# Gated linear attention and HGRN mixing layer with convolutional gated feed-forward

A Trainium2 kernel in raw Bass, and a series of changes to it. Each change is traced through the code, then its result is given.

The kernel runs four mixing groups of 18 weight units each, then the out projection, a normalised feed-forward part with a three-tap convolution, and a final norm. Weight units pass through a ring of six slots; ScalarE makes the high part `w_hi`, VectorE makes the remainder `w_lo`, and TensorE adds three products per pair in `three`. The sums are held in the eight banks of `ps`, from which ScalarE and VectorE take them. From the out projection's sums VectorE builds `hres`, TensorE sums its squares into `ps[:, B_MISC]` and transposes `hres` into token order, and VectorE copies the transposed blocks into `hres_tok`. Each engine runs its own instruction stream, and counted semaphores such as `hres_made`, `ht_done`, `ht_made` and `rn2_step` order them.

## The inputs

The reference program's inputs, by name, type and shape:

~~~text
x: float32 [1, 512, 1024]
c: float32 [1, 1024]
w_ada: float32 [1, 1024, 6144]
b_ada: float32 [1, 6144]
norm_mix_w: float32 [1, 1024]
w_in: float32 [1, 1024, 9232]
w_gk2: float32 [1, 16, 512]
b_gk2: float32 [1, 512]
gla_norm_w: float32 [1, 256]
hgrn_lb: float32 [2, 1024]
hgrn_norm_w: float32 [1, 128]
w_out: float32 [1, 1024, 1024]
norm_ffn_w: float32 [1, 1024]
w_up: float32 [1, 1024, 5632]
conv_w: float32 [1, 3, 5632]
conv_b: float32 [1, 5632]
w_down: float32 [1, 2816, 1024]
final_norm_w: float32 [1024]
~~~

## The kernel

This version passes the check below. Parts that the changes do not touch are left out, as marked.

~~~python
from contextlib import ExitStack
import concourse.bass as bass
from concourse import mybir
F32 = mybir.dt.float32
F32R = mybir.dt.float32r
BF16 = mybir.dt.bfloat16
U32 = mybir.dt.uint32
ALU = mybir.AluOpType
ACT = mybir.ActivationFunctionType
P = 128
D = 1024
T = 512
KT = D // P
TT = T // P
CHUNK = 64
NCH = T // CHUNK
GROUPS = 4
D_FF = 2816
FT = D_FF // P
GLA_QK, GLA_V, LOWRANK = 512, 1024, 16
GLA_DV = GLA_V // GROUPS
HGRN_DV = 128
LOGIT_NORM = 16.0
SCALE2 = 1.0 / 128
EPS = 1e-6
GQ, GK, GV, GG = 0, GLA_QK, 2 * GLA_QK, 2 * GLA_QK + GLA_V
GLR = GG + GLA_V
HQ = GLR + LOWRANK
HF, HI, HG, MA, MB = (HQ + i * D for i in range(1, 6))
VALUES = [(GV, 256), (GV + P, 256), (HI, 256), (HI + P, 256)]
REST = [(HF, 256), (HF + P, 256), (GG, 256), (GG + P, 256), (MA, 256), (MA + P, 256),
        (HQ, 256), (HQ + P, 256), (HG, 256), (HG + P, 256), (MB, 256), (MB + P, 256)]
UNITS_FIRST = VALUES + [(GQ, P), (GK, P)] + REST
UNITS = [(GQ, P), (GK, P)] + VALUES + REST
NU = len(UNITS)
U_MIX = 0
U_OUT = U_MIX + GROUPS * NU
U_UP = U_OUT + KT
U_DOWN = U_UP + 2 * FT
U_END = U_DOWN + FT
RING, RAW = 6, 3
AHEAD = 4
LAST = 18
S_A, S_HQ, S_B = 8, 12, 14
N_ACT, N_DVE = 16, 10
B_PROJ, B_MISC, B_STATE, B_O = 0, 2, 4, 6
V_BANKS = (0, 1, 4, 5)
OUT_BANKS = (0, 1, 4, 5)
TAKE_AFTER = (0, 1, 3, 5)
MISC_Z = 2
MISC_T = (2, 2, 3)
MISC_S = (3, 3, 2)
O_B = (6, 7, 2, 3)
GROUP_STATES = 3 * 7
EARLY = 3 * P
M_LO = (7, 7, 8, 8, 8, 8, 9, 10)
V_BADA, V_NMIX, V_NFFN, V_CONVB, V_LB, V_BGK = 0, 48, 56, 64, 108, 124
V_TAP0, V_TAP1, V_TAP2 = 128, 172, 256
PIECES = KT // 2
SUMS_AFTER = {(0, 0): 1, (1, 2): 2, (3, 2): 3}
TURN_AFTER = {(0, 1): 1, (1, 3): 2, (3, 3): 3}
def slot(u):
    return u % RING
def raw_slot(u):
    return (u - AHEAD) % RAW
def raw_count(u):
    return (u - AHEAD) // RAW + 1
def act_count(n):
    return n + 1 if n < S_HQ else n - 1
def dve_count(n):
    return n - S_A + 1
# ... lines 72 to 81 left out
ADA_LOADS = {5: (0,), 6: (1,), 8: (2,), 9: (3,), 11: (4, 5), 15: (6,), 16: (7,)}
ADA_LOADS_FIRST = {8: (0,), 9: (1,), 10: (2,), 12: (3,), 14: (4,), 16: (5,), 17: (6,), 18: (7,)}
ADA_ROWS = (1, 2, 4, 5, 7, 8, 11, 15)
ADA_ROWS_FIRST = (5, 6, 7, 8, 11, 12, 13, 15)
HI_AT = {0: (2, 3, 4), 1: (5,), 3: (6,), 4: (7,), 6: (8, 9, 10), 7: (11,), 8: (12,), 9: (13,),
         12: (14, 15, 16), 13: (17,), 14: (18,), 15: (19,)}
HI_AT_FIRST = {1: (5,), 4: (6,), 5: (7, 8), 6: (9, 10), 7: (11,), 8: (12,), 9: (13,),
               12: (14, 15, 16), 13: (17,), 14: (18,), 15: (19,)}
def build(nc, x, c, w_ada, b_ada, norm_mix_w, w_in, w_gk2, b_gk2, gla_norm_w, hgrn_lb, hgrn_norm_w,
          w_out, norm_ffn_w, w_up, conv_w, conv_b, w_down, final_norm_w, out):
    ctx = ExitStack()
    with ctx:
        def sem(name):
            return ctx.enter_context(nc.semaphore(name))
        def sbuf(stack):
            def alloc(name, shape, dt=F32):
                return stack.enter_context(nc.sbuf_tensor(name, shape, dt))
            return alloc
# ... lines 100 to 179 left out
        gf_dram = nc.dram_tensor("gf_dram", [D], F32, kind="Internal").ap()
        xT_dram = nc.dram_tensor("xT_saved_dram", [P, KT, T], F32, kind="Internal").ap()
        ps = ctx.enter_context(nc.psum_tensor("ps", [P, 8, T], F32))
# ... lines 183 to 292 left out
        def unit_view(w):
            return w[0].rearrange("(k p) c -> p k c", p=P)
        win_v, wout_v, wup_v, wada_v = map(unit_view, (w_in, w_out, w_up, w_ada))
        wdown_v = w_down[0].rearrange("(f p) n -> f p n", p=P)
        def prod_wait(eng, g, n):
            m, gg = (n - 2, g) if n >= 2 else (n - 2 + NU, g - 1)
            if m < S_A:
                eng.wait_ge(taken_act, gg * N_ACT + act_count(m))
            else:
                eng.wait_ge(taken_dve, gg * N_DVE + dve_count(m))
        def gla_u(i):
            a = ((i // 2) % 2) * 2 * P
            return ps[:, B_STATE + i % 2 + 2 * (i // 4), a:a + 2 * P]
# ... lines 306 to 322 left out
            def load(u, src, free):
                if free is not None:
                    sp.wait_ge(lo_made, free)
                sp.dma_start(raw[:, raw_slot(u)], src).then_inc(raw_in[raw_slot(u)], 16)
# ... lines 327 to 392 left out
        def _(pool):
# ... lines 394 to 415 left out
            def times_q(g, h, q):
                s = h % 2
                pool.wait_ge(exp_made, g * 15 + 5 * h + 4)
                pool.tensor_tensor(qs[:, s], qs[:, s], q, ALU.mult).then_inc(qq_made, 1)
                pool.wait_ge(exp_made, g * 15 + 5 * h + 5)
                pool.tensor_tensor(qe[:, s], qe[:, s], q, ALU.mult).then_inc(qq_made, 1)
# ... lines 422 to 429 left out
            def both(g, t):
                pool.wait_ge(y_made, g * 3 * TT + TT + 2 * t + 2)
                pool.tensor_tensor(gate[:, t], gate[:, t], gate[:, TT + t], ALU.add).then_inc(summed, 1)
            def group(g, first):
                pool.wait_ge(taken_act, g * N_ACT + act_count(4 if first else 0))
# ... lines 435 to 460 left out
        def _(act):
            def split_hi(u, count, free):
                act.wait_ge(raw_in[raw_slot(u)], count)
                if free is not None:
                    act.wait_ge(proj_done, free)
                act.activation(w_hi[:, slot(u)].rearrange("p k c -> p (k c)"),
                               raw[:, raw_slot(u)].rearrange("p k c -> p (k c)"), ACT.Copy).then_inc(hi_made, 1)
            def split_hi_g(g, n):
                u = U_MIX + n
                first = isinstance(g, int) and g == 0
                split_hi(u, (g * (NU // RAW) + raw_count(u)) * 16,
                         None if first and n < RING else g * NU + freed(n, first))
            act.wait_ge(rows_zero, 1)
            def row(dst, src, n):
                act.dma_start(rows[dst % P:dst % P + n, dst // P, :], src).then_inc(rows_in, 16)
# ... lines 476 to 483 left out
            act.wait_ge(cols_made, 3)
            act.activation(cols[:, 62:63], one_c, ACT.Sigmoid).then_inc(start_act, 1)
            act.wait_ge(c_turned, 1)
            act.activation(c_act, ps[:, 1, 0:KT], ACT.Sigmoid).then_inc(start_act, 1)
            act.activation(cols[:, 61:62], one_c, ACT.Sqrt).then_inc(start_act, 1)
            for t in range(TT):
                act.wait_ge(x_in[t], 16)
# ... lines 491 to 498 left out
            act.wait_ge(start_dve, 3)
            act.activation(rst[:, :], rst[:, :], ACT.Sqrt).then_inc(start_act, 1)
            act.wait_ge(x_turned, 2 * TT - 1)
            act.activation(xT[:, 0:4, (TT - 1) * P:], ps[:, 4].rearrange("p (k c) -> p k c", c=P),
# ... lines 503 to 505 left out
            def ada0_take(i):
                act.wait_ge(ada0_summed, i + 1)
                act.wait_ge(ada0_turned, i)
                act.activation(ada_row[:], ps[:, 7, 0:P], ACT.Copy).then_inc(ada0_row_made, 1)
            def first_hi(i):
                act.wait_ge(w_first_in[i], 32)
                act.activation(w_hi[:, 0:4, 2 * i:2 * i + 2].rearrange("p u k c -> p k u c"),
                               w_first[:, 2 * i:2 * i + 2], ACT.Copy).then_inc(hi_made, 1)
            ada0_take(0)
            first_hi(0)
            for k in range(KT):
                act.wait_ge(xs_made, k + 1)
                act.activation(h_hi[:, k], xs[:, k % 2], ACT.Identity, bias=ada[:, k:k + 1]).then_inc(h_hi_made, 1)
                act.activation(h_full[:, k], xs[:, k % 2], ACT.Identity, bias=ada[:, k:k + 1]
                               ).then_inc(h_full_made, 1)
# ... lines 521 to 525 left out
            act.activation(lbt[:, 1:3].rearrange("p a k -> p (a k)"), lbt[:, 1:3].rearrange("p a k -> p (a k)"),
                           ACT.Exp).then_inc(start_act, 1)
            act.wait_ge(lr_done, 1)
            act.activation(lrT[:, :], ps[:, B_MISC], ACT.Copy).then_inc(lr_taken, 1)
            def exps(g, h, inv):
                s = h % 2
# ... lines 532 to 534 left out
                else:
                    act.wait_ge(o_done, g * 3)
                act.activation(kp[:, s], d_last[:, s], ACT.Exp, scale=-inv).then_inc(exp_made, 1)
                act.activation(decay[:, h], bcum[:, s, CHUNK - 1::CHUNK], ACT.Exp, scale=inv).then_inc(exp_made, 1)
                act.activation(ks[:, s], d_ref[:, s], ACT.Exp, scale=-inv).then_inc(exp_made, 1)
                act.activation(qs[:, s], d_ref[:, s], ACT.Exp, scale=inv).then_inc(exp_made, 1)
                act.activation(qe[:, s], bcum[:, s], ACT.Exp, scale=inv).then_inc(exp_made, 1)
            def softplus(g):
                act.wait_ge(z_made, g + 1)
                act.activation(lg[:, 1], lg[:, 0], ACT.Abs).then_inc(soft_step, 1)
                act.wait_ge(soft_step, g * 3 + 1)
                act.activation(lg[:, 1], lg[:, 1], ACT.Exp, scale=-1.0).then_inc(soft_step, 1)
                act.wait_ge(soft_step, g * 3 + 2)
                act.activation(lg[:, 1], lg[:, 1], ACT.Ln, bias=one_c).then_inc(soft_step, 1)
            def take_kT(g, h):
                act.wait_ge(turned, g * 3 + h + 1)
                act.wait_ge(u_done, g * 3 + (1 if h == 2 else 0))
                act.activation(kT[:, h % 2].rearrange("p t c -> p (t c)"), ps[:, MISC_T[h]], ACT.Copy
                               ).then_inc(kT_made, 1)
# ... lines 554 to 561 left out
            def hgrn_rms(g):
# ... lines 563 to 569 left out
                root(g, 1, TT, 3 * TT, HGRN_DV)
                act.activation(cols[:, 62:63], one_c, ACT.Sigmoid)
            def root(g, i, a, b, dv):
                act.wait_ge(sq_made, g * 12 + b)
                act.wait_ge(y_made, g * 12)
                act.activation(rn[:, a:b], rms[:, a:b], ACT.Ln, bias=eps_c, scale=SCALE2 / dv).then_inc(rms_made, 1)
                act.wait_ge(rms_made, g * 2 + i + 1)
                act.activation(rn[:, a:b], rn[:, a:b], ACT.Exp, scale=-0.5).then_inc(rn_made, 1)
            def take_merged(g):
                act.wait_ge(xT_out, 16)
                act.wait_ge(mt_done, g * TT + TT)
                for i in range(2):
                    act.activation(merged[:, bass.ds(g * 2 + i, 1), :].rearrange("p a t -> p (a t)"),
                                   ps[:, B_STATE + i], ACT.Copy).then_inc(merged_made, 1)
            def merged_hi_early():
                act.wait_ge(merged_made, 6)
                act.wait_ge(proj_done, U_OUT - 1)
                for k in range(6):
                    act.activation(h_hi[:, k, 0:EARLY], merged[:, k, 0:EARLY], ACT.Copy).then_inc(m_hi_made, 1)
            def merged_hi_late(a, b):
                act.wait_ge(proj_done, U_OUT)
                act.activation(h_hi[:, a:b, EARLY:T], merged[:, a:b, EARLY:T], ACT.Copy).then_inc(m_hi_made, 1)
            def group(g, first, last):
                v0 = 0 if first else 2
                q0 = 4 if first else 0
                for n in range(NU):
# ... lines 596 to 599 left out
                    if n == 8:
                        for i in range(2):
                            act.wait_ge(sig_made, g * 4 + i + 1)
                            act.activation(lg[:, i], lg[:, i], ACT.Ln, bias=lb[:, bass.ds(g * 2 + i, 1)],
                                           scale=omlb[:, bass.ds(g * 2 + i, 1)]).then_inc(ln_made, 1)
                        take_kT(g, 0)
                    if n == 10:
# ... lines 607 to 632 left out
                    elif n in (6, 7):
# ... lines 634 to 638 left out
                            act.wait_ge(kk_made, g * 6 + 2)
                        act.activation(lg[:, i], bank, ACT.Sigmoid).then_inc(sig_made, 1)
                        act.activation(key[:, i], bank, ACT.Sigmoid, scale=-1.0).then_inc(taken_act, 1)
                    elif S_HQ <= n < S_B:
                        act.wait_ge(qq_made, g * 6 + 2)
                        act.activation(qry[:, n - S_HQ], bank, ACT.Sigmoid).then_inc(sig_made, 1)
                    else:
                        j = n - S_A if n < S_HQ else n - S_B + TT
                        if last and n == NU - 1:
                            merged_hi_late(0, 2)
                        if not first or j >= 2:
                            act.wait_ge(gated, g * 2 * TT + j - 1)
                        act.activation(sg[:, j % 2], bank, ACT.Sigmoid).then_inc(taken_act, 1)
            group(0, True, False)
            with act.Fori(1, GROUPS - 1) as g:
                group(g, False, False)
            group(GROUPS - 1, False, True)
            merged_hi_late(2, 6)
            def split_u(u):
                split_hi(u, 16 * raw_count(u), u - 5)
            split_hi(U_OUT + 2, 16 * raw_count(U_OUT + 2), U_OUT)
            split_hi(U_OUT + 3, 16 * raw_count(U_OUT + 3), U_OUT)
            act.wait_ge(mt_done, GROUPS * TT)
            for k in (6, 7):
                act.activation(h_hi[:, k], ps[:, B_STATE + k - 6], ACT.Copy).then_inc(m_hi_made, 1)
            split_hi(U_OUT + 4, 16 * raw_count(U_OUT + 4), U_OUT)
            split_hi(U_OUT + 5, 16 * raw_count(U_OUT + 5), U_OUT)
            act.activation(cols[:, 62:63], one_c, ACT.Ln).then_inc(start_act, 1)
            for j in range(KT):
                act.wait_ge(hres_made, j + 1)
                if j >= 3:
                    act.wait_ge(sq2_summed, j - 2)
                act.activation(n_tmp[:, j % 2] if j else rn2[:], hres[:, j], ACT.Square).then_inc(sq2_made, 1)
                act.wait_ge(a_ffn_made, 1)
                act.activation(prod[:, KT + j], hres[:, j], ACT.Copy, scale=a_ffn[:, j:j + 1]).then_inc(ha_made, 1)
                if 1 <= j < KT - 1:
                    split_u(U_OUT + j + 5)
            act.wait_ge(ss2_done, 1)
            act.activation(rn2[:], ps[:, B_MISC], ACT.Ln, bias=eps_c, scale=1.0 / D).then_inc(rn2_step, 1)
            act.wait_ge(rn2_step, 1)
            act.activation(rn2[:], rn2[:], ACT.Exp, scale=-0.5).then_inc(rn2_step, 1)
            for k in range(KT):
                act.wait_ge(n_made, k + 1)
                act.activation(h_hi[:, k], n_tmp[:, k % 2], ACT.Identity, bias=ada[:, 24 + k:25 + k]
                               ).then_inc(n_hi_made, 1)
            split_u(U_UP + 4)
            split_u(U_UP + 5)
            def conv_unit(r, m):
                u = U_UP + m
                if not (isinstance(r, int) and m < 2):
                    split_hi(u + AHEAD, (r * 2 + raw_count(u + AHEAD)) * 16, r * 6 + u + AHEAD - 5)
                ch = r * 3 + (m // 2) + (m % 2) * FT
                act.wait_ge(proj_done, r * 6 + u + 1)
                act.activation(conv[:, m], ps[:, m], ACT.Identity, bias=vecs[:, bass.ds(ch + V_CONVB, 1)],
                               scale=vecs[:, bass.ds(ch + V_TAP2, 1)]).then_inc(conv_a, 1)
            def silu_unit(r, m):
                act.wait_ge(conv_made, r * 6 + m + 1)
                act.activation(conv[:, m], conv[:, m], ACT.Silu).then_inc(gate_made, 1)
            for m in range(6):
                conv_unit(0, m)
                if m % 2:
                    silu_unit(0, m - 1)
            with act.Fori(1, 7) as r:
                for m in range(6):
                    act.wait_ge(prod_made, r * 3 + m // 2 - 2)
                    conv_unit(r, m)
                    if m % 2:
                        silu_unit(r, m - 1)
            def prod_hi(r, f, free, dst=None):
                act.wait_ge(prod_made, r * 6 + f + 1)
                act.wait_ge(proj_done, free)
                act.activation(dst if dst is not None else h_hi[:, f % 6], prod[:, bass.ds(r * 6 + f, 1), :].rearrange("p a t -> p (a t)"),
                               ACT.Copy).then_inc(p_hi_made, 1)
            act.wait_ge(prod_made, 19)
            for m in range(2):
                u = U_UP + 42 + m
                split_hi(u + AHEAD, 16 * raw_count(u + AHEAD), u + AHEAD - 5)
                if m == 1:
                    prod_hi(0, 0, 0, p0_hi[:])
                act.wait_ge(proj_done, u + 1)
                ch = 21 + m * FT
                act.activation(conv[:, m], ps[:, m], ACT.Identity, bias=vecs[:, V_CONVB + ch:V_CONVB + ch + 1],
                               scale=vecs[:, V_TAP2 + ch:V_TAP2 + ch + 1]).then_inc(conv_a, 1)
            act.wait_ge(conv_made, 43)
            act.activation(conv[:, 0], conv[:, 0], ACT.Silu).then_inc(gate_made, 1)
            for f in range(1, AHEAD):
                prod_hi(0, f, U_DOWN)
            with act.Fori(0, 3) as r:
                for m in range(6):
                    u = U_DOWN + m + AHEAD
                    split_hi(u, (r * 2 + raw_count(u)) * 16, r * 6 + u - 5)
                    prod_hi(r, m + AHEAD, r * 6 + max(u - 5, U_DOWN))
            act.activation(cols[:, 62:63], one_c, ACT.Sqrt).then_inc(start_act, 1)
            for t in range(TT):
                for half in range(2):
# ... lines 734 to 736 left out
                act.wait_ge(frs_made, 2 * t + 2)
                act.activation(frs[:, t:t + 1], frs[:, t:t + 1], ACT.Sqrt, scale=float(D)).then_inc(fsq_made, 1)
                act.wait_ge(fsq_made, 3 * t + 3)
                if t < TT - 1:
                    act.wait_ge(fin_weighed, 2 * t + 2)
                    weighed = prod[:, 4 + 2 * t:6 + 2 * t].rearrange("p a b -> p (a b)")
                    act.activation(weighed, weighed, ACT.Copy, scale=frs[:, t:t + 1]
                                   ).then_inc(fin_made, 1)
                else:
                    act.wait_ge(fin_weighed, 2 * t + 1)
                    act.activation(prod[:, 4 + 2 * t], prod[:, 4 + 2 * t], ACT.Copy, scale=frs[:, t:t + 1]
                                   ).then_inc(fin_last_act, 1)
        @block.vector
        def _(dve):
            def split_lo(u, count):
                dve.wait_ge(hi_made, count)
                dve.tensor_tensor(w_lo[:, slot(u)].rearrange("p k c -> p (k c)"),
                                  raw[:, raw_slot(u)].rearrange("p k c -> p (k c)"),
                                  w_hi[:, slot(u)].rearrange("p k c -> p (k c)").bitcast(F32),
                                  ALU.subtract).then_inc(lo_made, 1)
            dve.memset(rows[:], 0.0).then_inc(rows_zero, 1)
            dve.memset(cols[:, 0:1], EPS).then_inc(cols_made, 1)
            dve.memset(cols[:, 1:2], 1.0).then_inc(cols_made, 1)
            dve.memset(qscale, float(SCALE2) ** 0.5).then_inc(cols_made, 1)
            dve.wait_ge(start_act, 2)
            dve.tensor_tensor(c_act, ps[:, 1, 0:KT], c_act, ALU.mult).then_inc(start_dve, 1)
            dve.wait_ge(start_dve, 1)
            dve.tensor_copy(c_rep[:], c_act.unsqueeze(2).to_broadcast([P, KT, 32])).then_inc(c_rep_made, 1)
            def ada0_finish(i):
                k0 = 2 * i
                def part(ap):
                    return ap.rearrange("p (a b) -> p a b", b=KT)[:, :, k0:k0 + 2]
                dve.wait_ge(ada0_turned, i + 1)
                dve.tensor_tensor(part(ada[:, 0:16]),
                                  ps[:, 3, 0:P].rearrange("p (a b c) -> p a b c", b=2, c=32)[:, :, :, 0],
                                  part(vecs[:, V_BADA:V_BADA + 16]), ALU.add).then_inc(ada0_made, 1)
                dve.wait_ge(ada0_made, 2 * i + 1)
                dve.scalar_tensor_tensor(out=a_mix[:, k0:k0 + 2], in0=ada[:, 8 + k0:10 + k0], scalar=1.0,
                                         in1=vecs[:, V_NMIX + k0:V_NMIX + k0 + 2],
                                         op0=ALU.add, op1=ALU.mult).then_inc(ada0_made, 1)
                dve.wait_ge(ada0_made, 2 * i + 2)
            def x_scaled(k):
                if k >= 2:
                    dve.wait_ge(h_full_made, k - 1)
                    dve.wait_ge(h_lo_made, k - 1)
                dve.scalar_tensor_tensor(out=xs[:, k % 2], in0=xT[:, k], scalar=a_mix[:, k:k + 1], in1=rb[:],
                                         op0=ALU.mult, op1=ALU.mult).then_inc(xs_made, 1)
            def h_rest(k):
                dve.wait_ge(h_hi_made, k + 1)
                dve.scalar_tensor_tensor(out=h_lo[:, k], in0=xs[:, k % 2], scalar=ada[:, k:k + 1],
                                         in1=h_hi[:, k].bitcast(F32), op0=ALU.add, op1=ALU.subtract
                                         ).then_inc(h_lo_made, 1)
            def first_lo(i):
                dve.wait_ge(hi_made, i + 1)
                part = w_hi[:, 0:4, 2 * i:2 * i + 2].rearrange("p u k c -> p k u c")
                dve.tensor_tensor(w_lo[:, 0:4, 2 * i:2 * i + 2].rearrange("p u k c -> p k u c"),
                                  w_first[:, 2 * i:2 * i + 2], part.bitcast(F32), ALU.subtract).then_inc(lo_made, 1)
            for t in range(TT):
                if t == TT - 1:
                    dve.wait_ge(start_act, 7)
                    dve.tensor_scalar(rst, ssq, 1.0 / D, EPS, ALU.mult, ALU.add).then_inc(start_dve, 1)
                    dve.wait_ge(start_dve, 2)
                    dve.reciprocal(rst, rst).then_inc(start_dve, 1)
                dve.wait_ge(x_turned, 2 * t + 2)
                dve.tensor_copy(xT[:, 4:8, t * P:(t + 1) * P], ps[:, 2 + (2 * t + 1) % 4].rearrange("p (k c) -> p k c", c=P)
# ... lines 802 to 831 left out
            dve.wait_ge(start_act, 9)
            dve.tensor_tensor(lbt[:, 3], lbt[:, 1], lbt[:, 2], ALU.add).then_inc(start_dve, 1)
            dve.wait_ge(start_dve, 7)
            dve.reciprocal(lbt[:, 4], lbt[:, 3]).then_inc(start_dve, 1)
            dve.wait_ge(start_dve, 8)
            dve.tensor_tensor(lb, lbt[:, 1], lbt[:, 4], ALU.mult).then_inc(start_dve, 1)
            dve.wait_ge(start_dve, 9)
            dve.tensor_scalar(omlb, lb, -1.0, 1.0, ALU.mult, ALU.add).then_inc(start_dve, 1)
            dve.wait_ge(gk2_in, 4 * 16)
            def decays(g, h, b):
# ... lines 842 to 845 left out
                src = lg[:, max(h - 1, 0)]
                dve.tensor_tensor_scan(bcum[:, b], scan_mask[:], src, 0.0, ALU.mult, ALU.add).then_inc(scan_made, 1)
                dve.wait_ge(scan_made, g * 3 + h + 1)
                for dst, at in ((d_last, CHUNK - 1), (d_ref, CHUNK // 2 - 1)):
# ... lines 850 to 863 left out
            def mask_scores(g, h):
                dve.wait_ge(scored, g * 3 + h + 1)
                dve.wait_ge(o_done, g * 3 + (1 if h == 2 else 0))
                dve.wait_ge(sT_made, g * 3 + h)
                dve.memset(cols[:, 63:64], 0.0)
                dve.copy_predicated(sT[:, h % 2], causal[:].bitcast(U32).unsqueeze(1).to_broadcast([P, TT, P]),
                                    ps[:, MISC_S[h]].rearrange("p (t i) -> p t i", i=P)).then_inc(sT_made, 1)
# ... lines 871 to 886 left out
            def silu(g, i):
                dve.wait_ge(sig_made, g * 4 + 2 + i + 1)
                dve.tensor_tensor(qry[:, i], ps[:, B_PROJ + (U_MIX + S_HQ + i) % 2], qry[:, i], ALU.mult
                                  ).then_inc(taken_dve, 1)
# ... lines 891 to 902 left out
            def gla_y(g, t):
                dve.wait_ge(rn_made, g * 2 + 1)
                dve.wait_ge(gated, g * 2 * TT + t + 1)
                dve.scalar_tensor_tensor(out=gate[:, t], in0=ps[:, B_O + t // 2, (t % 2) * 2 * P:(t % 2 + 1) * 2 * P],
                                         scalar=rn[:, t:t + 1], in1=gate[:, t], op0=ALU.mult, op1=ALU.mult
                                         ).then_inc(y_made, 1)
# ... lines 909 to 916 left out
            def ada_rows(g, m):
                dve.wait_ge(ada_in[m % 2], (g * 4 + m // 2 + 1) * 16)
                if m == 0:
                    dve.wait_ge(ada_summed, g)
                    ins = dve.tensor_scalar(ada_acc[:], ada_w[:, 0], c_act[:, 0:1], None, ALU.mult)
                else:
                    dve.wait_ge(ada_used, g * KT + m)
                    ins = dve.scalar_tensor_tensor(out=ada_acc[:], in0=ada_w[:, m % 2], scalar=c_act[:, m:m + 1],
                                                   in1=ada_acc[:], op0=ALU.mult, op1=ALU.add)
                ins.then_inc(ada_used, 1)
            def gla_z(g):
                dve.wait_ge(z_done, g + 1)
                dve.tensor_scalar(lg[:, 0], ps[:, MISC_Z], vecs[:, bass.ds(g + V_BGK, 1)], None, ALU.add
                                  ).then_inc(z_made, 1)
            def gla_decays(g):
                dve.wait_ge(soft_step, g * 3 + 3)
                dve.scalar_tensor_tensor(out=lg[:, 0], in0=lg[:, 0], scalar=0.0, in1=lg[:, 1],
                                         op0=ALU.min, op1=ALU.subtract).then_inc(la_made, 1)
                dve.wait_ge(la_made, g + 1)
                decays(g, 0, 0)
            def merged_lo_late(a, b, count):
                dve.wait_ge(m_hi_made, count)
                dve.tensor_tensor(h_lo[:, a:b, EARLY:T], merged[:, a:b, EARLY:T],
                                  h_hi[:, a:b, EARLY:T].bitcast(F32), ALU.subtract).then_inc(m_lo_made, 1)
            def group(g, first, last):
# ... lines 942 to 946 left out
                for n in range(NU):
# ... lines 948 to 962 left out
                    if first and n == 7:
                        dve.wait_ge(nw_in, 32)
                        for w_b in (gnw_b, hnw_b):
                            dve.tensor_scalar(w_b[:], w_b[:], qscale, None, ALU.mult).then_inc(nw_made, 1)
                        dve.wait_ge(nw_made, 2)
                    if n == (6 if first else 5):
# ... lines 969 to 984 left out
                    if n in rows_at:
                        ada_rows(g, rows_at.index(n))
                    if n == 17:
                        dve.wait_ge(ada_summed, g + 1)
                        dve.tensor_tensor(ada[:, bass.ds(g * 8 + 16, 8)], ps[:, B_STATE + 1, 3 * P:3 * P + 8],
                                          vecs[:, bass.ds(g * 8 + V_BADA + 16, 8)], ALU.add).then_inc(ada_made, 1)
                    if last and n == NU - 1:
                        for k in range(6):
                            dve.wait_ge(m_hi_made, k + 1)
                            dve.tensor_tensor(h_lo[:, k, 0:EARLY], merged[:, k, 0:EARLY],
                                              h_hi[:, k, 0:EARLY].bitcast(F32), ALU.subtract).then_inc(m_lo_made, 1)
                        merged_lo_late(0, 2, 7)
                    if S_HQ <= n < S_B:
                        silu(g, n - S_HQ)
                    elif n >= S_A:
                        weigh(g, n)
                    if n == 16:
                        for t in range(TT - 1):
                            hgrn_y(g, t)
            group(0, True, False)
            with dve.Fori(1, GROUPS - 1) as g:
                group(g, False, False)
            group(GROUPS - 1, False, True)
            merged_lo_late(2, 6, 8)
            hgrn_y(GROUPS - 1, TT - 1)
            split_lo(U_OUT + 2, U_OUT + 3)
            split_lo(U_OUT + 3, U_OUT + 4)
            for k in (6, 7):
                dve.wait_ge(m_hi_made, k + 3)
                dve.tensor_tensor(h_lo[:, k], ps[:, B_STATE + k - 6], h_hi[:, k].bitcast(F32), ALU.subtract
                                  ).then_inc(m_lo_made, 1)
            split_lo(U_OUT + 4, U_OUT + 5)
            split_lo(U_OUT + 5, U_OUT + 6)
            dve.wait_ge(ada_made, GROUPS)
            dve.scalar_tensor_tensor(out=a_ffn, in0=ada[:, 32:40], scalar=1.0, in1=vecs[:, V_NFFN:V_NFFN + 8],
                                     op0=ALU.add, op1=ALU.mult).then_inc(a_ffn_made, 1)
            dve.wait_ge(xT_back, 16)
            def take_token_major(t):
                dve.wait_ge(ht_done, t + 1)
                dve.tensor_copy(hres_tok[:, t].rearrange("p (a b) -> p a b", a=2),
                                ps[:, B_O - 2 * (t % 2):B_O - 2 * (t % 2) + 2]).then_inc(ht_made, 1)
            for j in range(KT):
                dve.wait_ge(proj_done, U_OUT + max(j, 1) + 1)
                dve.scalar_tensor_tensor(out=hres[:, j], in0=ps[:, OUT_BANKS[j % 4]],
                                         scalar=ada[:, 16 + j:17 + j], in1=hres[:, j],
                                         op0=ALU.mult, op1=ALU.add).then_inc(hres_made, 1)
                if j >= 2:
                    dve.wait_ge(sq2_made, j)
                    if j >= 3:
                        dve.wait_ge(sq2_summed, j - 2)
                    dve.tensor_tensor(rn2[:], rn2[:], n_tmp[:, (j - 1) % 2], ALU.add).then_inc(sq2_summed, 1)
                    split_lo(U_OUT + j + 4, U_OUT + j + 5)
            dve.wait_ge(rn2_step, 2)
            dve.wait_ge(ha_made, KT)
            def n_scaled(k):
                if k >= 2:
                    dve.wait_ge(n_lo_made, k - 1)
                dve.tensor_tensor(n_tmp[:, k % 2], prod[:, KT + k], rn2[:], ALU.mult).then_inc(n_made, 1)
            n_scaled(0)
            for k in range(KT):
                if k < KT - 1:
                    n_scaled(k + 1)
                dve.wait_ge(n_hi_made, k + 1)
                dve.scalar_tensor_tensor(out=h_lo[:, k], in0=n_tmp[:, k % 2], scalar=ada[:, 24 + k:25 + k],
                                         in1=h_hi[:, k].bitcast(F32), op0=ALU.add, op1=ALU.subtract
                                         ).then_inc(n_lo_made, 1)
                if k in TAKE_AFTER:
                    take_token_major(TAKE_AFTER.index(k))
            split_lo(U_UP + 4, U_UP + 5)
            split_lo(U_UP + 5, U_UP + 6)
            def taps(r, m, b, end):
                ch = r * 3 + (m // 2) + (m % 2) * FT if end is None else end + (m % 2) * FT
                dve.wait_ge(conv_a, r * 6 + b + 1)
                dve.scalar_tensor_tensor(out=conv[:, m, 1:T], in0=ps[:, m, 0:T - 1],
                                         scalar=vecs[:, bass.ds(ch + V_TAP1, 1)], in1=conv[:, m, 1:T],
                                         op0=ALU.mult, op1=ALU.add).then_inc(conv_b_, 1)
                dve.wait_ge(conv_b_, r * 6 + b + 1)
                dve.scalar_tensor_tensor(out=conv[:, m, 2:T], in0=ps[:, m, 0:T - 2],
                                         scalar=vecs[:, bass.ds(ch + V_TAP0, 1)], in1=conv[:, m, 2:T],
                                         op0=ALU.mult, op1=ALU.add).then_inc(conv_made, 1)
            def up_round(r, first):
                for m in range(6):
                    u = U_UP + m + AHEAD
                    if not (first and m < 2):
                        split_lo(u, r * 6 + u + 1)
                    taps(r, m, m, None)
            up_round(0, True)
            with dve.Fori(1, 7) as r:
                up_round(r, False)
            def prod_lo(r, f, lo=None, hi=None):
                dve.wait_ge(p_hi_made, r * 6 + f + 1)
                if lo is None:
                    lo, hi = h_lo[:, f % 6], h_hi[:, f % 6]
                dve.tensor_tensor(lo, prod[:, bass.ds(r * 6 + f, 1), :].rearrange("p a t -> p (a t)"),
                                  hi.bitcast(F32), ALU.subtract).then_inc(p_lo_made, 1)
            for m in range(2):
                u = U_UP + 42 + m + AHEAD
                split_lo(u, u + 1)
                if m == 1:
# ... lines 1084 to 1095 left out
            for t in range(TT):
                for half in range(2):
# ... lines 1098 to 1102 left out
                    dve.wait_ge(fin_step, i + 1)
                    dve.tensor_tensor(hres_tok[:, t, d], hres_tok[:, t, d], y, ALU.add).then_inc(fin_step, 1)
                    dve.wait_ge(fin_step, i + 2)
                    dve.tensor_tensor(prod[:, 4 + 2 * t + half], hres_tok[:, t, d], fw_b[:, d], ALU.mult
                                      ).then_inc(fin_weighed, 1)
                dve.wait_ge(fsq_made, 3 * t + 2)
                dve.tensor_scalar(frs[:, t:t + 1], fss[:, 2 * t:2 * t + 1], fss[:, 2 * t + 1:2 * t + 2], EPS * D,
                                  ALU.add, ALU.add).then_inc(frs_made, 1)
                dve.wait_ge(frs_made, 2 * t + 1)
                dve.reciprocal(frs[:, t:t + 1], frs[:, t:t + 1]).then_inc(frs_made, 1)
            dve.wait_ge(fin_weighed, 2 * TT)
            dve.wait_ge(fsq_made, 3 * TT)
            dve.tensor_scalar(prod[:, 5 + 2 * t], prod[:, 5 + 2 * t], frs[:, t:t + 1], None, ALU.mult
                              ).then_inc(fin_last_dve, 1)
        @block.tensor
        def _(pe):
            def three(dst, pairs, start=True, stop=True):
                n = len(pairs)
                for i, ((a_hi, a_lo), (b_hi, b_lo)) in enumerate(pairs):
                    pe.matmul(dst, a_hi, b_hi, start=start and i == 0, stop=False)
                    pe.matmul(dst, a_hi, b_lo, start=False, stop=False)
                    last = pe.matmul(dst, a_lo, b_hi, start=False, stop=stop and i == n - 1)
                return last
            def unit(u, bank):
                s = slot(u)
                return three(ps[:, bank], [((w_hi[:, s, k], w_lo[:, s, k]), (h_hi[:, k], h_lo[:, k]))
                                           for k in range(KT)])
# ... lines 1130 to 1154 left out
            def ada0_turn(i):
                pe.wait_ge(ada0_row_made, i + 1)
                pe.wait_ge(ada0_made, 2 * i)
                pe.transpose(ps[:, 3, 0:P], ada_row[:], ident[:]).then_inc(ada0_turned, 1)
# ... lines 1159 to 1167 left out
            def low_rank_part(half):
                for k in range(4 * half, 4 * half + 4):
                    pe.wait_ge(h_full_made, k + 1)
                    j = 32 * (k % 4)
                    last = pe.matmul(ps[j:j + 32, B_MISC], w_lr[:, k], h_full[:, k], start=half == 0, stop=half == 1)
                return last
# ... lines 1174 to 1193 left out
            def turn(g, h):
                pe.wait_ge(kk_made, g * 6 + 2 * h + 1)
                for t in range(TT):
                    last = pe.transpose(ps[:, MISC_T[h], t * P:(t + 1) * P], kp[:, h % 2, t * P:(t + 1) * P], ident[:])
                last.then_inc(turned, 1)
# ... lines 1199 to 1260 left out
            def low_rank(g):
                pe.wait_ge(gk2_made, g + 1)
                pe.wait_ge(lr_taken, 1)
                pe.wait_ge(sT_made, g * 3)
                pe.wait_ge(y_made, g * 12)
                pe.matmul(ps[:, MISC_Z], gk2_g[:], lrT[:], start=True, stop=True).then_inc(z_done, 1)
# ... lines 1267 to 1324 left out
                        last.then_inc(ada_summed, 1)
            group(0, True)
            with pe.Fori(1, GROUPS) as g:
                group(g, False)
            def interleaved(u0, banks, ready, counts, between):
                pe.wait_ge(lo_made, u0 + len(banks))
                for k in range(KT):
                    if k in (2, 4):
                        between(k)
                    pe.wait_ge(ready, counts[k])
                    for i, bank in enumerate(banks):
                        s = slot(u0 + i)
                        last = three(ps[:, bank], [((w_hi[:, s, k], w_lo[:, s, k]), (h_hi[:, k], h_lo[:, k]))],
                                     start=k == 0, stop=k == KT - 1)
                        if k == KT - 1:
                            last.then_inc(proj_done, 1)
            pe.wait_ge(taken_act, GROUPS * N_ACT)
            pe.wait_ge(taken_dve, GROUPS * N_DVE)
            interleaved(U_OUT, OUT_BANKS[:2], m_lo_made, M_LO, lambda k: merged_turn(GROUPS - 1) if k == 4 else None)
            for j in range(2, KT):
                pe.wait_ge(lo_made, U_OUT + j + 1)
                if j >= 4:
                    pe.wait_ge(hres_made, j - 3)
                unit(U_OUT + j, OUT_BANKS[j % 4]).then_inc(proj_done, 1)
            def token_major(t):
                if t == 0:
                    pe.wait_ge(y_made, 12 * GROUPS)
                if t == 1:
                    pe.wait_ge(hres_made, KT)
                if t >= 2:
                    pe.wait_ge(ht_made, t - 1)
                for k in range(KT):
                    last = pe.transpose(ps[:, B_O - 2 * (t % 2) + k // 4, (k % 4) * P:(k % 4 + 1) * P],
                                        hres[:, k, t * P:(t + 1) * P], ident[:])
                last.then_inc(ht_done, 1)
            pe.wait_ge(sq2_summed, KT - 2)
            pe.wait_ge(sT_made, 3 * GROUPS)
            pe.matmul(ps[:, B_MISC], ones[:], rn2[:], start=True, stop=False)
            pe.wait_ge(sq2_made, KT)
            pe.matmul(ps[:, B_MISC], ones[:], n_tmp[:, (KT - 1) % 2], start=False, stop=True).then_inc(ss2_done, 1)
            for t in range(2):
                token_major(t)
            def up_unit(r, m, b):
                pe.wait_ge(lo_made, r * 6 + U_UP + b + 1)
                return unit(U_UP + m, m)
            pe.wait_ge(rn2_step, 1)
            interleaved(U_UP, range(4), n_lo_made, range(1, KT + 1), lambda k: token_major(1 + k // 2))
            pe.wait_ge(ht_made, TT)
            for m in (4, 5):
                up_unit(0, m, m).then_inc(proj_done, 1)
            with pe.Fori(1, 7) as r:
                for m in range(6):
                    pe.wait_ge(conv_made, r * 6 + m - 5)
                    up_unit(r, m, m).then_inc(proj_done, 1)
            for m in range(2):
                pe.wait_ge(conv_made, 42 + m - 5)
                up_unit(0, m, 42 + m).then_inc(proj_done, 1)
            def down(a_hi, a_lo, u, t, half, start=False, stop=False):
                s = slot(u)
                tok = slice(t * P, (t + 1) * P)
                cols_ = slice(4 * half, 4 * half + 4)
                return three(ps[:, 2 * t + half].rearrange("p (a b) -> p a b", b=P),
                             [((a_hi[:, tok], a_lo[:, tok]),
                               (w_hi[:, s, cols_], w_lo[:, s, cols_]))], start=start, stop=stop)
            pe.wait_ge(ht_made, TT)
            pe.wait_ge(lo_made, U_DOWN + 1)
            pe.wait_ge(p_lo_made, 1)
            pe.wait_ge(conv_made, 42)
            for t in (3, 1, 2, 0):
                if t == 0:
                    pe.wait_ge(conv_made, 2 * FT)
                for half in range(2):
                    last = down(p0_hi, p0_lo, U_DOWN, t, half, start=True)
            last.then_inc(proj_done, 1)
            def down_unit(r, m):
                pe.wait_ge(lo_made, r * 6 + U_DOWN + m + 1)
                pe.wait_ge(p_lo_made, r * 6 + m + 1)
                for t in range(TT):
                    for half in range(2):
                        last = down(h_hi[:, m % 6], h_lo[:, m % 6], U_DOWN + m, t, half)
                last.then_inc(proj_done, 1)
# ... lines 1406 to 1417 left out
_INS = ["x", "c", "w_ada", "b_ada", "norm_mix_w", "w_in", "w_gk2", "b_gk2", "gla_norm_w", "hgrn_lb",
        "hgrn_norm_w", "w_out", "norm_ffn_w", "w_up", "conv_w", "conv_b", "w_down", "final_norm_w"]
def kernel(**inputs):
# ... lines 1421 to 1425 left out
    for name in _INS:
        a = np.ascontiguousarray(inputs[name])
        arrays[f"in_{name}_dram"] = a
        args.append(nc.dram_tensor(f"in_{name}_dram", a.shape, mybir.dt.from_np(a.dtype), kind="ExternalInput").ap())
    out = nc.dram_tensor("out_dram", (1, T, D), F32, kind="ExternalOutput").ap()
# ... lines 1431 to 1434 left out
~~~

## The check

Each version is built for the chip and then run in the instruction-level simulator with its race detector on. The run must end, and the outputs must be finite and agree with the reference within bounds. A version can fail by a data race (a PSUM bank conflict among them), a semaphore race, a deadlock, NaN or inf, wrong values, a read of memory that it has not written, or a refusal by the build. The simulator fills memory that was never written with NaN and refuses most reads of bytes that still belong to an earlier tile.

## Change 1, to the kernel above

~~~diff
--- before.py
+++ after.py
@@ -663,7 +663,6 @@
                 act.activation(h_hi[:, k], ps[:, B_STATE + k - 6], ACT.Copy).then_inc(m_hi_made, 1)
             split_hi(U_OUT + 4, 16 * raw_count(U_OUT + 4), U_OUT)
             split_hi(U_OUT + 5, 16 * raw_count(U_OUT + 5), U_OUT)
-            act.activation(cols[:, 62:63], one_c, ACT.Ln).then_inc(start_act, 1)
             for j in range(KT):
                 act.wait_ge(hres_made, j + 1)
                 if j >= 3:
@@ -674,9 +673,7 @@
                 if 1 <= j < KT - 1:
                     split_u(U_OUT + j + 5)
             act.wait_ge(ss2_done, 1)
-            act.activation(rn2[:], ps[:, B_MISC], ACT.Ln, bias=eps_c, scale=1.0 / D).then_inc(rn2_step, 1)
-            act.wait_ge(rn2_step, 1)
-            act.activation(rn2[:], rn2[:], ACT.Exp, scale=-0.5).then_inc(rn2_step, 1)
+            act.activation(rn2[:], ps[:, B_MISC], ACT.Sqrt, bias=eps_c, scale=1.0 / D).then_inc(rn2_step, 1)
             for k in range(KT):
                 act.wait_ge(n_made, k + 1)
                 act.activation(h_hi[:, k], n_tmp[:, k % 2], ACT.Identity, bias=ada[:, 24 + k:25 + k]
@@ -1034,6 +1031,10 @@
                         dve.wait_ge(sq2_summed, j - 2)
                     dve.tensor_tensor(rn2[:], rn2[:], n_tmp[:, (j - 1) % 2], ALU.add).then_inc(sq2_summed, 1)
                     split_lo(U_OUT + j + 4, U_OUT + j + 5)
+            for t in range(TT - 1):
+                take_token_major(t)
+            dve.wait_ge(rn2_step, 1)
+            dve.reciprocal(rn2[:], rn2[:]).then_inc(rn2_step, 1)
             dve.wait_ge(rn2_step, 2)
             dve.wait_ge(ha_made, KT)
             def n_scaled(k):
@@ -1048,8 +1049,8 @@
                 dve.scalar_tensor_tensor(out=h_lo[:, k], in0=n_tmp[:, k % 2], scalar=ada[:, 24 + k:25 + k],
                                          in1=h_hi[:, k].bitcast(F32), op0=ALU.add, op1=ALU.subtract
                                          ).then_inc(n_lo_made, 1)
-                if k in TAKE_AFTER:
-                    take_token_major(TAKE_AFTER.index(k))
+                if k == 1:
+                    take_token_major(TT - 1)
             split_lo(U_UP + 4, U_UP + 5)
             split_lo(U_UP + 5, U_UP + 6)
             def taps(r, m, b, end):
@@ -1349,7 +1350,7 @@
             def token_major(t):
                 if t == 0:
                     pe.wait_ge(y_made, 12 * GROUPS)
-                if t == 1:
+                if t < 2:
                     pe.wait_ge(hres_made, KT)
                 if t >= 2:
                     pe.wait_ge(ht_made, t - 1)
@@ -1360,15 +1361,16 @@
             pe.wait_ge(sq2_summed, KT - 2)
             pe.wait_ge(sT_made, 3 * GROUPS)
             pe.matmul(ps[:, B_MISC], ones[:], rn2[:], start=True, stop=False)
+            token_major(0)
             pe.wait_ge(sq2_made, KT)
             pe.matmul(ps[:, B_MISC], ones[:], n_tmp[:, (KT - 1) % 2], start=False, stop=True).then_inc(ss2_done, 1)
-            for t in range(2):
+            for t in range(1, TT):
                 token_major(t)
             def up_unit(r, m, b):
                 pe.wait_ge(lo_made, r * 6 + U_UP + b + 1)
                 return unit(U_UP + m, m)
             pe.wait_ge(rn2_step, 1)
-            interleaved(U_UP, range(4), n_lo_made, range(1, KT + 1), lambda k: token_major(1 + k // 2))
+            interleaved(U_UP, range(4), n_lo_made, range(1, KT + 1), lambda k: None)
             pe.wait_ge(ht_made, TT)
             for m in (4, 5):
                 up_unit(0, m, m).then_inc(proj_done, 1)
~~~

The change computes `rn2` as a ScalarE `Sqrt` followed by a VectorE `reciprocal`, drops the `Ln` warm-up, and places all four `token_major` calls ahead of `interleaved(U_UP, ...)`, most of their copies ahead of the reciprocal. Two things are to be checked: whether `ht_done` and `ht_made` let every transpose and copy finish without overwriting an uncopied bank, and whether `n_scaled` reads `rn2` only after the reciprocal.

`token_major(t)` writes banks 6 and 7 for even `t`, 4 and 5 for odd `t`, and adds one to `ht_done`; `take_token_major(t)` waits for `t + 1`. Blocks 0 and 1 wait for `hres_made` at 8, so VectorE's out-projection reads of banks 4 and 5 are past; block 0 also waits for `y_made` at 48. Block 2 waits for `ht_made` at 1 and block 3 at 2, the copies out of those same banks. The fourth copy needs `ht_done` at 4, signalled ahead of `interleaved`. No bank is overwritten early and no circle forms. The transposes of block 0 stand inside bank 2's open sum but clear written bits only in banks 6 and 7.

`rn2_step` gets one increment from `Sqrt` and one from `reciprocal`. ScalarE writes `rn2` after `ss2_done`, when both matmuls have finished. VectorE inverts it after a wait for 1 and enters `n_scaled` after a wait for 2. The root of mean plus `EPS`, inverted, is the same factor. TensorE's wait for 1 puts bank 2's next write behind ScalarE's read.

Verdict: it passes the check.

Result: the version passed the check.

## Change 2, on top of change 1

~~~diff
--- before.py
+++ after.py
@@ -663,6 +663,7 @@
                 act.activation(h_hi[:, k], ps[:, B_STATE + k - 6], ACT.Copy).then_inc(m_hi_made, 1)
             split_hi(U_OUT + 4, 16 * raw_count(U_OUT + 4), U_OUT)
             split_hi(U_OUT + 5, 16 * raw_count(U_OUT + 5), U_OUT)
+            act.activation(cols[:, 62:63], one_c, ACT.Sqrt).then_inc(start_act, 1)
             for j in range(KT):
                 act.wait_ge(hres_made, j + 1)
                 if j >= 3:
@@ -1370,7 +1371,7 @@
                 pe.wait_ge(lo_made, r * 6 + U_UP + b + 1)
                 return unit(U_UP + m, m)
             pe.wait_ge(rn2_step, 1)
-            interleaved(U_UP, range(4), n_lo_made, range(1, KT + 1), lambda k: None)
+            interleaved(U_UP, range(4), n_lo_made, range(1, KT + 1), lambda k: token_major(1 + k // 2))
             pe.wait_ge(ht_made, TT)
             for m in (4, 5):
                 up_unit(0, m, m).then_inc(proj_done, 1)
~~~

The change adds a one-column `Sqrt` on ScalarE before the `hres` loop and makes `interleaved(U_UP, ...)` call `token_major(2)` and `token_major(3)` again at `k` 2 and 4. Two things are to be checked: whether `take_token_major` has finished reading each PSUM bank pair before the repeated transposes write it, and whether the extra `ht_done` increments leave every wait on that semaphore correct.

In `interleaved`, `between(k)` stands ahead of `pe.wait_ge(ready, counts[k])`, so at `k` 2 TensorE has waited for `n_lo_made` at 2, and at `k` 4 for 4. The copy of block 2 from banks 6 and 7 stands before the reciprocal, ahead of every `n_lo_made` increment. The copy of block 3 from banks 4 and 5, under `if k == 1:`, stands between the second and third increments. The Trainium skill ("PSUM — Partial Sum Buffer") gives VectorE a strict FIFO queue, so 2 covers the first copy and 4 the second. Each repeated transpose writes a pair already copied.

`ht_done` now ends at 6, while its printed waits, all in `take_token_major`, are 1 to 4. Blocks 0 to 3 make the first four increments in order, since matmuls complete in program order; the fifth and sixth come later and meet no threshold early. `ht_made` still ends at 4, so `pe.wait_ge(ht_made, TT)` still follows all four copies. The added `Sqrt` writes column 62 of `cols`, which no printed line reads.

Verdict: it passes the check.

Result: the version passed the check.

## Change 3, on top of change 1

~~~diff
--- before.py
+++ after.py
@@ -663,6 +663,7 @@
                 act.activation(h_hi[:, k], ps[:, B_STATE + k - 6], ACT.Copy).then_inc(m_hi_made, 1)
             split_hi(U_OUT + 4, 16 * raw_count(U_OUT + 4), U_OUT)
             split_hi(U_OUT + 5, 16 * raw_count(U_OUT + 5), U_OUT)
+            act.activation(cols[:, 62:63], one_c, ACT.Sqrt).then_inc(start_act, 1)
             for j in range(KT):
                 act.wait_ge(hres_made, j + 1)
                 if j >= 3:
@@ -1350,7 +1351,7 @@
             def token_major(t):
                 if t == 0:
                     pe.wait_ge(y_made, 12 * GROUPS)
-                if t < 2:
+                if t == 1:
                     pe.wait_ge(hres_made, KT)
                 if t >= 2:
                     pe.wait_ge(ht_made, t - 1)
~~~

The change adds a one-column `Sqrt` on ScalarE before the `hres` loop and limits the `hres_made` wait in `token_major` to `t == 1`. Two things are to be checked: whether the wait on `sq2_summed` for `KT - 2` ensures that all of `hres` is written before `token_major(0)` reads it, and whether banks 6 and 7 are free when `token_major(0)` writes them.

`sq2_summed` is incremented once for each `j` from 2 to 7, six times in all, and TensorE waits for `KT - 2`, which is 6, before the first matmul on `B_MISC`. The sixth increment belongs to the `tensor_tensor` at `j` 7, which VectorE issues behind the write of `hres[:, 7]` with `hres_made` at 8. That sum also waits for `sq2_made` at 7, so ScalarE has already read blocks 0 to 6 after waiting on `hres_made`. VectorE's queue is strict FIFO, so the sixth sum follows the last `hres` write. `token_major(0)` therefore finds all eight blocks written.

Banks 6 and 7 are `B_O` and `B_O + 1`, read by `gla_y`, which adds to `y_made`. The waits use `g * 12` per group, and `token_major(0)` keeps its wait for `12 * GROUPS`, 48, the total of four groups. The out projection uses `OUT_BANKS`, 0, 1, 4 and 5, and the open sum uses bank 2, so neither touches them. `token_major(1)` keeps the wait on `hres_made` for banks 4 and 5.

Verdict: it passes the check.

Result: the version passed the check.

## Change 4, on top of change 1

This one passes the check and is taken as given; later changes start from it.

~~~diff
--- before.py
+++ after.py
@@ -663,6 +663,7 @@
                 act.activation(h_hi[:, k], ps[:, B_STATE + k - 6], ACT.Copy).then_inc(m_hi_made, 1)
             split_hi(U_OUT + 4, 16 * raw_count(U_OUT + 4), U_OUT)
             split_hi(U_OUT + 5, 16 * raw_count(U_OUT + 5), U_OUT)
+            act.activation(cols[:, 62:63], one_c, ACT.Sqrt).then_inc(start_act, 1)
             for j in range(KT):
                 act.wait_ge(hres_made, j + 1)
                 if j >= 3:
~~~

## Change 5, on top of change 4

~~~diff
--- before.py
+++ after.py
@@ -1034,9 +1034,9 @@
                     split_lo(U_OUT + j + 4, U_OUT + j + 5)
             for t in range(TT - 1):
                 take_token_major(t)
+            dve.wait_ge(ss2_done, 1)
+            dve.tensor_scalar(rn2[:], ps[:, B_MISC], EPS * D, -0.5, ALU.add, ALU.mult).then_inc(rn2_step, 1)
             dve.wait_ge(rn2_step, 1)
-            dve.reciprocal(rn2[:], rn2[:]).then_inc(rn2_step, 1)
-            dve.wait_ge(rn2_step, 2)
             dve.wait_ge(ha_made, KT)
             def n_scaled(k):
                 if k >= 2:
~~~

The change replaces VectorE's `reciprocal` of `rn2` with a `tensor_scalar` from `ps[:, B_MISC]` after `ss2_done`, and lowers the following `rn2_step` wait to 1. Two things are to be checked: whether the add and multiply leave the inverse root mean square in `rn2`, and whether `ss2_done` and `rn2_step` order this instruction and `n_scaled` against ScalarE's `Sqrt` into `rn2`.

The new `tensor_scalar` takes the sum of squares from `ps[:, B_MISC]`, adds `EPS * D` and multiplies by -0.5. `ALU.mult` is a product, so the result is minus half the sum, not an inverse root; no reciprocal remains after it, and ScalarE's `Sqrt` takes the bank, not this result. As a factor in `n_scaled` that is a wrong value, but it would show only in the comparison of outputs.

`ss2_done` is raised once, by the second matmul, and both engines wait for it at 1. ScalarE then runs `Sqrt` from `ps[:, B_MISC]` into `rn2`, and VectorE runs the new instruction from the same bank 2 into the same `rn2`. VectorE's wait on `rn2_step` stands behind its own instruction, and its earlier waits on ScalarE concern work ahead of the `Sqrt`, the last of it squares and weight splits. Neither instruction waits for the other. The Trainium skill ("PSUM — Partial Sum Buffer") counts two engines reading one bank and quadrant at once as a collision. The two writes of `rn2` are unordered as well, but the clash of reads comes before the later result is written.

Verdict: it fails with a data race.

Result: the version failed with a data race.

~~~text
PsumBankConflict: PSUM bank conflict (core 0): DVE READ(ps) and the earlier Activation READ(ps) both use PSUM bank 2, partitions 0-31, and nothing orders them: the earlier instruction is Activation instruction #401 and engine DVE is only synchronized with Activation instructions through #399. Two engines may not access one 2048-byte PSUM bank within the same 32-partition quadrant at the same time, reads included and whether or not their bytes overlap (here partitions 0-127 on Activation and 0-127 on DVE): the bank is one single-ported RAM per partition and the hardware does not arbitrate. On trn2 the NEFF runs to completion and NRT reports TRAINIUM_NC_ERROR_TYPE_PSUM_COLLISION (NRT_EXEC_COMPLETED_WITH_ERR, code 1004), a colliding read can return corrupted data and a colliding Activation or DVE write is mostly dropped; measured for every pairing of a PE write, an Activation read or write and a DVE read or write in one block, clean across quadrants and across banks. Order the two with a semaphore wait, or put them on different banks. (neuron-cc's scheduler fences such pairs, in a pass concourse does not run; Tile serializes the accesses to each PSUM bank.)
[cut]
~~~
